# A change to a kernel

A Trainium2 kernel in Tile. Each change is traced through the code before it is run; then its result is given, and at the end why.

## The inputs

From the reference program:

~~~python
D_MODEL = 1024
BATCH = 1
SEQ = 2048
DEPTH = 1
HEAD_A = 64
N_HEADS_A = 8
C_A = N_HEADS_A * HEAD_A
R_DECAY = 64
R_ICLR = 64
R_VRES = 32
GN_EPS = HEAD_A * 1e-5
C_B = 512
CONV_W = 3
C_C = 512
POOL_WINDOWS = (2, 4, 8, 16)
N_POOL_GROUPS = 4
G_C = C_C // N_POOL_GROUPS
N_BRANCH = 3
BRANCH_W = 512
NORM_EPS = 1e-6
N_RWKV_IN = 4 * C_A + R_DECAY + R_ICLR
N_CONV_IN = 4 * C_B
N_POOL_IN = 2 * C_C
N_GATE_IN = N_BRANCH * D_MODEL
N_IN = N_RWKV_IN + N_CONV_IN + N_POOL_IN + N_GATE_IN
kernel_name = 'hybrid_rwkv7_shortconv_pool_gated_parallel'
_drawn_inputs = setup_inputs
def setup_inputs(seed: int = 0) -> dict:
    key = jax.random.key(seed)
    ks = iter(jax.random.split(key, 32))
    nrm = lambda shape, scale: scale * jax.random.normal(next(ks), shape, jnp.float32)
    uni = lambda shape, lo, hi: jax.random.uniform(next(ks), shape, jnp.float32, lo, hi)
    L = DEPTH
    Lv = DEPTH - 1
    return {
        'x': nrm((BATCH, SEQ, D_MODEL), 1.0),
        'pre_norm_w': 1.0 + nrm((L, D_MODEL), 0.1),
        'post_norm_w': 1.0 + nrm((L, D_MODEL), 0.1),
        'w_in': nrm((L, D_MODEL, N_IN), D_MODEL ** -0.5),
        'mu_shift': uni((L, N_RWKV_IN), 0.0, 1.0),
        'rwkv_w0': uni((L, C_A), -6.0, -1.0),
        'rwkv_w_up': nrm((L, R_DECAY, C_A), 0.1 * R_DECAY ** -0.5),
        'rwkv_a0': nrm((L, C_A), 0.1),
        'rwkv_a_up': nrm((L, R_ICLR, C_A), R_ICLR ** -0.5),
        'rwkv_k_k': 0.85 + nrm((L, C_A), 0.05),
        'rwkv_k_a': 1.0 + nrm((L, C_A), 0.05),
        'rwkv_r_k': nrm((L, N_HEADS_A, HEAD_A), 0.1),
        'rwkv_gn_w': 1.0 + nrm((L, C_A), 0.1),
        'rwkv_gn_b': nrm((L, C_A), 0.02),
        'vres_down': nrm((Lv, D_MODEL, R_VRES), D_MODEL ** -0.5),
        'vres_mu': uni((Lv, R_VRES), 0.0, 1.0),
        'vres_v0': nrm((Lv, C_A), 0.1),
        'vres_up': nrm((Lv, R_VRES, C_A), R_VRES ** -0.5),
        'conv_w': nrm((L, CONV_W, C_B), CONV_W ** -0.5),
        'pool_w': nrm((L, N_POOL_GROUPS, G_C, G_C), G_C ** -0.5),
        'pool_scale': 1.0 + nrm((L, C_C), 0.1),
        'w_branch': nrm((L, N_BRANCH, BRANCH_W, D_MODEL), BRANCH_W ** -0.5),
        'w_out': nrm((L, D_MODEL, D_MODEL), D_MODEL ** -0.5),
    }
def setup_inputs(seed=0):
    import zlib
    import numpy as np
    out = dict(_drawn_inputs(seed))
    spreads = {}
    factors = {'rwkv_w_up': 33.002, 'rwkv_a0': 4.165, 'rwkv_k_k': 8.262, 'rwkv_gn_b': 7.843}
    for name, (base, spread) in spreads.items():
        noise = np.random.default_rng([zlib.crc32(name.encode()), seed]).standard_normal(out[name].shape)
        drawn = base * np.exp(spread * noise) if base else spread * noise
        out[name] = __import__('jax').numpy.asarray(drawn.astype(out[name].dtype))
    for name, factor in factors.items():
        out[name] = (out[name] * factor).astype(out[name].dtype)
    return out
~~~

## The kernel

This version passes the check below.

~~~python
import math
from contextlib import ExitStack
import concourse.bass as bass
import concourse.tile as tile
from concourse import mybir
from concourse.masks import make_identity
from concourse._compat import with_exitstack
F32 = mybir.dt.float32
F32R = mybir.dt.float32r
BF16 = mybir.dt.bfloat16
AF = mybir.ActivationFunctionType
ALU = mybir.AluOpType
AX = mybir.AxisListType
PSUM = bass.MemoryType.PSUM
P = 128
D = 1024
T = 2048
TH = 1024
BLK = 512
HK = 4
OPS = ("B11", "B21", "T2", "T1", "T3", "B22", "T4")
NB = TH // BLK
KT = D // P
C_A = 512
NCT = 4
N_RWKV = 4 * C_A + 128
OFF_CONV = N_RWKV
OFF_POOL = OFF_CONV + 4 * 512
OFF_GATE = OFF_POOL + 2 * 512
GN_EPS = 64 * 1e-5
NORM_EPS = 1e-6
WINDOWS = (2, 4, 8, 16)
DECAY = math.exp(-0.5)
V_MU = 0
V_W0 = 17
V_A0 = 21
V_KK = 25
V_KA = 29
V_RK = 33
V_GNW = 37
V_GNB = 41
V_CONV = 45
V_PS = 57
V_N = 61
@with_exitstack
def trunk_kernel(ctx, tc, x, pre_norm_w, post_norm_w, w_in, mu_shift, rwkv_w0, rwkv_w_up,
                 rwkv_a0, rwkv_a_up, rwkv_k_k, rwkv_k_a, rwkv_r_k, rwkv_gn_w, rwkv_gn_b,
                 conv_w, pool_w, pool_scale, w_branch, w_out, out):
    nc = tc.nc
    pe, act, dve, pool, sp = nc.tensor, nc.scalar, nc.vector, nc.gpsimd, nc.sync
    xT = x[0]
    outT = out[0]
    w_in = w_in[0]
    w_branch = w_branch[0]
    w_out = w_out[0]
    pool_w = pool_w[0]
    cst = ctx.enter_context(tc.tile_pool(name="cst", bufs=1))
    hp_ = ctx.enter_context(tc.tile_pool(name="hT", bufs=7))
    wp = ctx.enter_context(tc.tile_pool(name="wp", bufs=3))
    wk = ctx.enter_context(tc.tile_pool(name="wk", bufs=6))
    xp = ctx.enter_context(tc.tile_pool(name="xp", bufs=3))
    rp = ctx.enter_context(tc.tile_pool(name="rp", bufs=1))
    ps = ctx.enter_context(tc.tile_pool(name="ps", bufs=4, space=PSUM))
    rD = tc.dram_tile([P, NCT, T], F32, name="rD")
    kD = tc.dram_tile([P, NCT, T], F32, name="kD")
    vD = tc.dram_tile([P, NCT, T], F32, name="vD")
    zD = tc.dram_tile([P, NCT, T], F32, name="zD")
    loraD = [tc.dram_tile([P, NCT, T], F32, name=f"lora{n}D") for n in range(2)]
    yD = [tc.dram_tile([P, NCT, T], F32, name=f"yD{n}") for n in range(3)]
    pD = tc.dram_tile([P, NCT, T], F32, name="pD")
    gD = [tc.dram_tile([KT, P, T], F32, name=f"gD{n}") for n in range(3)]
    mD = tc.dram_tile([P, KT, T], F32, name="mD")
    hD = {o: tc.dram_tile([P, HK, BLK], F32, name=f"hD{o}") for o in OPS}
    wD = {o: tc.dram_tile([P, HK, BLK], F32, name=f"wD{o}") for o in OPS if o[0] == "T"}
    hR = {(0, 0): hD["B11"], (1, 0): hD["B21"], (1, 1): hD["B22"],
          (0, 1): tc.dram_tile([P, HK, BLK], F32, name="hDB12")}
    def mm_bank():
        return ps.tile([P, BLK], F32, tag="mm", name="mm")
    def rk_bank():
        return ps.tile([P, BLK], F32, tag="rk", name="rk")
    def work(name):
        return wk.tile([P, BLK + 16], F32, tag="wk", name=name)
    def bc(ap, axis, n):
        u = ap.unsqueeze(axis)
        shape = list(u.shape)
        shape[axis] = n
        return u.to_broadcast(shape)
    def half_of(h):
        return slice(h * 64, h * 64 + 64)
    last_x, last_lo = [None], [None]
    def load_x(j, n):
        xt = rp.tile([P, D], F32, tag=("XA", "BK", "GB", "BKs")[n % 4], name="xt")
        last_x[0] = sp.dma_start(xt, xT[j * P:(j + 1) * P, :]).ins
        return xt
    ident = cst.tile([P, P], F32, name="ident")
    make_identity(nc, ident)
    mhalf = cst.tile([P, 8], F32, name="mhalf")
    pool.memset(mhalf, -0.5)
    x0 = [load_x(0, 0), load_x(4, 1)]
    prow = rp.tile([KT, P], F32, tag="sb", name="prow")
    sp.dma_start(prow, pre_norm_w[0].rearrange("(n p) -> n p", p=P))
    x0 += [load_x(1, 2), load_x(5, 3)]
    pvec = cst.tile([P, KT], F32, name="pvec")
    vec = cst.tile([P, V_N], F32, name="vec")
    def vcol(c):
        return vec[:, c:c + 1]
    def wsplit(src):
        hi = wp.tile([P, HK, P], F32R, tag="wh", name="wh")
        act.copy(hi, src)
        lo = wp.tile([P, HK, P], F32R, tag="wl", name="wl")
        pool.tensor_tensor(lo, src, hi.bitcast(F32), ALU.subtract)
        return hi, lo
    def raw_piece(src):
        w = wp.tile([P, HK, P], F32, tag="ws", name="ws", bufs=5)
        sp.dma_start(w, src)
        return w
    def w_block(w, q, c):
        return w[q * BLK:(q + 1) * BLK, c:c + P].rearrange("(k p) n -> p k n", p=P)
    def load_w(w, c):
        return [wsplit(raw_piece(w_block(w, q, c))) for q in range(w.shape[0] // BLK)]
    def in_pair(ops, c1, c2, sink):
        return pair(ops, [w_block(w_in, q, c) for c in (c1, c2) for q in range(2)], sink)
    def product(bank, wt, op, start, stop=True):
        (hi, lo), (th, tl) = wt, op
        for k in range(HK):
            pe.matmul(bank, hi[:, k, :], th[k], start=start and k == 0, stop=False, skip_group_check=True)
            pe.matmul(bank, hi[:, k, :], tl[k], start=False, stop=False, skip_group_check=True)
            pe.matmul(bank, lo[:, k, :], th[k], start=False, stop=stop and k == HK - 1, skip_group_check=True)
    sums = [pool, pool, pool, pool]
    def pair(ops, blocks, sink):
        a11, a21, a22, a12 = [raw_piece(blocks[n]) for n in (0, 2, 3, 1)]
        ba, bb = mm_bank(), mm_bank()
        product(ba, wsplit(a11), ops["B11"], True)
        p1 = work("p1")
        act.copy(p1[:, 16:], ba)
        sums[0].tensor_tensor(a11, a11, a21, ALU.subtract)
        yield
        product(bb, wsplit(a12), ops["B21"], True)
        dve.tensor_tensor(p1[:, 16:], p1[:, 16:], bb, ALU.add)
        s = wp.tile([P, HK, P], F32, tag="s", name="s", bufs=1)
        sums[1].tensor_tensor(s, a22, a11, ALU.subtract)
        sink(0, 0, p1[:, 16:], p1)
        yield
        product(ba, wsplit(s), ops["T2"], False)
        u2 = work("u2")
        act.copy(u2[:, 16:], ba)
        sums[2].tensor_tensor(a21, a21, a22, ALU.add)
        yield
        product(bb, wsplit(a21), ops["T1"], True)
        p5 = work("p5")
        act.copy(p5[:, 16:], bb)
        sums[3].tensor_tensor(a12, a12, s, ALU.subtract)
        yield
        product(ba, wsplit(a11), ops["T3"], False)
        u3 = work("u3")
        act.copy(u3[:, 16:], ba)
        dve.tensor_tensor(u3[:, 16:], u3[:, 16:], p5[:, 16:], ALU.add)
        sink(1, 1, u3[:, 16:], u3)
        yield
        product(bb, wsplit(a12), ops["B22"], False)
        dve.tensor_tensor(u2[:, 16:], u2[:, 16:], bb, ALU.add)
        sink(0, 1, u2[:, 16:], u2)
        yield
        product(ba, wsplit(a22), ops["T4"], False)
        sink(1, 0, ba, None)
        yield
    def single(ops, c, sink):
        a1, a2 = load_w(w_in, c)
        ba, bb = mm_bank(), mm_bank()
        product(ba, a1, ops["B11"], True)
        p1 = work("p1")
        act.copy(p1[:, 16:], ba)
        yield
        product(bb, a1, ops["T1"], True, False)
        yield
        product(ba, a2, ops["B21"], False)
        first = sink(0, ba)
        yield
        product(bb, a2, ops["B22"], False)
        dve.tensor_tensor(p1[:, 16:], p1[:, 16:], bb, ALU.add)
        second = sink(1, p1[:, 16:])
        yield
        yield from first
        yield from second
    def project(pieces, rhs_hi, rhs_lo, blocks):
        banks = [mm_bank() for _ in blocks]
        nk = 4 * len(pieces)
        for k in range(nk):
            hi, lo = pieces[k // 4]
            hi, lo = hi[:, k % 4, :], lo[:, k % 4, :]
            first, last = k == 0, k == nk - 1
            for bank, b in zip(banks, blocks):
                pe.matmul(bank, hi, rhs_hi(b, k), start=first, stop=False)
            for bank, b in zip(banks, blocks):
                pe.matmul(bank, hi, rhs_lo(b, k), start=False, stop=False)
            for bank, b in zip(banks, blocks):
                pe.matmul(bank, lo, rhs_hi(b, k), start=False, stop=last)
            if k % 2 == 1:
                yield
        return banks
    def new_op(o):
        hi = hp_.tile([P, HK, BLK], F32R, tag="hh", name=f"h{o}")
        lo = hp_.tile([P, HK, BLK], F32R, tag="hl", name=f"l{o}")
        return [hi[:, k, :] for k in range(HK)], [lo[:, k, :] for k in range(HK)]
    def spare_op(o):
        hi = rp.tile([P, HK, BLK], F32R, tag="XA", name=f"h{o}")
        lo = [rp.tile([P, 2, BLK], F32R, tag=t, name=f"l{o}") for t in ("BK", "GB")]
        return [hi[:, k, :] for k in range(HK)], [lo[k // 2][:, k % 2, :] for k in range(HK)]
    def fill_op(op, k, t, eng):
        act.copy(op[0][k], t)
        eng.tensor_tensor(op[1][k], t, op[0][k].bitcast(F32), ALU.subtract)
    def normalise(xs):
        ss = xp.tile([P, 4], F32, tag="ss", name="ss")
        for q, xt in enumerate(xs):
            act.activation(rk_bank(), xt, AF.Square, accum_out=ss[:, q:q + 1])
        rstd(ss)
        for xt in xs:
            dve.tensor_scalar(xt, xt, ss[:, 3:4], None, ALU.mult)
    def transposed(xt, q, o):
        bank = rk_bank()
        for k in range(HK):
            pe.transpose(bank[:, k * P:(k + 1) * P], xt[:, k * P:(k + 1) * P], ident)
        dve.tensor_tensor(o.rearrange("p (k t) -> p k t", k=HK), bank.rearrange("p (k t) -> p k t", k=HK),
                          bc(pvec[:, q * HK:(q + 1) * HK], 2, P), ALU.mult)
    LO = [pool if c == "p" else dve for c in "pdpdppddddd"]
    def first_ops(x0):
        ops = {o: (hp_.tile([P, HK, BLK], F32R, tag="hh", name=f"h{o}"),
                   hp_.tile([P, HK, BLK], F32R, tag="hl", name=f"l{o}")) for o in OPS}
        xs = dict(zip((0, 4, 1, 5), x0))
        pps = rk_bank()
        pe.transpose(pps[:, :KT], prow, ident[0:KT, 0:KT])
        dve.tensor_copy(pvec, pps[:, :KT])
        tiles = {}
        def fetch(j):
            for b in range(2):
                jj = j + 4 * b
                xt = xs[jj] if jj in xs else load_x(jj, 2 * j + b)
                tiles[j, b] = [xt[:, q * BLK:(q + 1) * BLK] for q in range(2)]
                normalise(tiles[j, b])
        fetch(0)
        for j in range(4):
            B = {}
            for b in range(2):
                for q in range(2):
                    t = flat(el("B"))
                    transposed(tiles[j, b][q], q, t)
                    B[q, b] = t
            if j < 3:
                fetch(j + 1)
            c0 = slice(j * P, (j + 1) * P)
            def put(o, t, eng):
                hi, lo = ops[o]
                t3 = t.rearrange("p (k t) -> p k t", k=HK)
                act.copy(hi[:, :, c0], t3)
                ins = eng.tensor_tensor(lo[:, :, c0], t3, hi[:, :, c0].bitcast(F32), ALU.subtract).ins
                if eng is pool:
                    last_lo[0] = ins
            t1, t2, t3, t4 = [flat(el("T")) for _ in range(4)]
            put("B11", B[0, 0], LO[0])
            LO[7].tensor_tensor(t1, B[0, 1], B[0, 0], ALU.subtract)
            put("B21", B[1, 0], LO[1])
            LO[8].tensor_tensor(t3, B[1, 1], B[0, 1], ALU.subtract)
            LO[9].tensor_tensor(t2, t3, B[0, 0], ALU.add)
            put("T2", t2, LO[2])
            put("T1", t1, LO[3])
            put("T3", t3, LO[4])
            LO[10].tensor_tensor(t4, B[1, 0], t2, ALU.subtract)
            put("B22", B[1, 1], LO[5])
            put("T4", t4, LO[6])
        return {o: ([h[:, k, :] for k in range(HK)], [l[:, k, :] for k in range(HK)]) for o, (h, l) in ops.items()}
    def stage_ops(half):
        for j in range(TH // P):
            t0 = half * TH + j * P
            b, c0 = divmod(j, BLK // P)
            xs = []
            for q in range(2):
                xt = work("xt")[:, :BLK]
                sp.dma_start(xt, xT[t0:t0 + P, q * BLK:(q + 1) * BLK])
                xs.append(xt)
            yield
            normalise(xs)
            yield
            for q in range(2):
                t = work("hB")[:, :BLK]
                transposed(xs[q], q, t)
                sp.dma_start(hR[q, b][:, :, c0 * P:(c0 + 1) * P], t.rearrange("p (k t) -> p k t", k=HK))
            yield
        yield from stage_sums(lambda q, b, k, cs: hR[q, b][:, k, cs], hD)
    def stage_sums(block, dst):
        for k in range(2 * HK):
            k, cs = k // 2, slice(k % 2 * 256, k % 2 * 256 + 256)
            B = {}
            for q in range(2):
                t = work("hB")
                for b in range(2):
                    B[q, b] = t[:, b * 256:(b + 1) * 256]
                    sp.dma_start(B[q, b], block(q, b, k, cs))
            yield
            for o, out_, a, b in (("T1", B[0, 0], B[0, 1], B[0, 0]), ("T3", B[0, 1], B[1, 1], B[0, 1]),
                                  ("T2", B[1, 1], B[1, 1], B[0, 0]), ("T4", B[1, 0], B[1, 0], B[1, 1])):
                dve.tensor_tensor(out_, a, b, ALU.subtract)
                sp.dma_start(dst[o][:, k, cs], out_)
            yield
    class Lazy(dict):
        def __init__(self, order, load, ahead):
            self.order, self.load, self.ahead = list(order), load, ahead
        def __getitem__(self, o):
            while self.order and (o in self.order or self.ahead):
                if o not in self.order and len(self) - self.index(o) > self.ahead:
                    break
                n = self.order.pop(0)
                self[n] = self.load(n)
            return super().__getitem__(o)
        def index(self, o):
            return list(self).index(o)
    early = {}
    def prefetch_op(o, ks):
        for k in ks:
            t = early[o, k] = work("hB")[:, :BLK]
            sp.dma_start(t, hD[o][:, k, :])
    def load_op(o):
        op = new_op(o)
        for k in range(HK):
            if (o, k) not in early:
                prefetch_op(o, [k])
            fill_op(op, k, early[o, k], dve)
        return op
    def rstd(ss):
        pool.tensor_tensor(ss[:, 2:3], ss[:, 0:1], ss[:, 1:2], ALU.add)
        pool.tensor_scalar(ss[:, 2:3], ss[:, 2:3], 1.0 / D, NORM_EPS, ALU.mult, ALU.add)
        pool.tensor_tensor(ss[:, 3:4], ss[:, 2:3], mhalf[:, 0:1], ALU.pow)
    def rwkv_cols(half, c, b, val):
        t0 = half * TH + b * BLK
        pm = work("pm")
        dve.tensor_copy(pm[:, 0:1], shc[:, c:c + 1])
        act.activation(pm[:, 1:BLK + 1], val, AF.Copy, scale=vcol(V_MU + c))
        dve.tensor_copy(shc[:, c:c + 1], pm[:, BLK:BLK + 1])
        sh = pm[:, 0:BLK]
        dve.scalar_tensor_tensor(sh, val, omu[:, c:c + 1], sh, ALU.mult, ALU.add)
        kind, i = divmod(c, NCT)
        if kind == 4:
            act.activation(sh[0:64], sh[0:64], AF.Tanh)
            return sh
        if kind == 3:
            sh = silu2(sh)
        sp.dma_start((rD, kD, vD, zD)[kind][:, i, t0:t0 + BLK], sh)
    def rwkv_pair(half, h, c):
        later = []
        def sink(e, b, val, _):
            if (e, b) == (1, 1):
                later.append(val)
                return
            rwkv_cols(half, c + e, b, val)
            if e == 1:
                rwkv_cols(half, c + 1, 1, later[0])
        yield from in_pair(h, c * P, (c + 1) * P, sink)
    def rwkv_single(half, h, c):
        up = wp.tile([P, HK, P], F32, tag="ws", name="up", bufs=5)
        for n, w in enumerate((rwkv_w_up, rwkv_a_up)):
            sp.dma_start(up[half_of(n)], w[0].rearrange("k (i n) -> k i n", i=NCT))
        uh, ul = wsplit(up)
        def sink(b, val):
            t0 = half * TH + b * BLK
            sh = rwkv_cols(half, c, b, val)
            th, tl = [wp.tile([P, HK, P], F32R, tag=t, name=t).rearrange("p k n -> p (k n)") for t in ("wh", "wl")]
            act.copy(th, sh)
            dve.tensor_tensor(tl, sh, th.bitcast(F32), ALU.subtract)
            def products():
                for n, bias in enumerate((hw0, ha0)):
                    ns = half_of(n)
                    for i in range(NCT):
                        bank = mm_bank()
                        pe.matmul(bank, uh[ns, i, :], th[ns], start=True, stop=False)
                        pe.matmul(bank, uh[ns, i, :], tl[ns], start=False, stop=False)
                        pe.matmul(bank, ul[ns, i, :], th[ns], start=False, stop=True)
                        o = work("lo")[:, :BLK]
                        act.activation(o, bank, AF.Tanh, bias=bias[:, i:i + 1], scale=0.5)
                        sp.dma_start(loraD[n][:, i, t0:t0 + BLK], o)
                    yield
            return products()
        yield from single(h, c * P, sink)
    def el(name):
        return rp.tile([P, 8, 65], F32, tag="e", name=name, bufs=10)
    def flat(t):
        return t.rearrange("p a b -> p (a b)")[:, :BLK]
    def it(t):
        return flat(t).rearrange("p (i t) -> p i t", i=NCT)
    def ct(t):
        return flat(t).rearrange("p (a t) -> p a t", t=64)
    def c4(ap):
        return ap.rearrange("p (i c) t -> p i c t", c=2)
    def rwkv_group(g):
        t0 = g * P
        r, k, v, sw, ta = el("r"), el("k"), el("v"), el("sw"), el("ta")
        for t, d in ((k, kD), (sw, loraD[0]), (ta, loraD[1]), (v, vD), (r, rD)):
            sp.dma_start(it(t), d[:, :, t0:t0 + P])
        yield 1
        kk, sq = el("kk"), el("sq")
        dve.tensor_tensor(it(kk), it(k), bc(vec[:, V_KK:V_KK + 4], 2, P), ALU.mult)
        act.activation(flat(sq), flat(kk), AF.Square)
        yield 1
        bs = rk_bank()
        for i in range(NCT):
            pe.matmul(bs[:, 2 * i:2 * i + 2], it(sq)[:, i], blockones[:, 0:P:64], start=True, stop=True)
        bv = rk_bank()
        for i in range(NCT):
            pe.transpose(bv[:, i * P:(i + 1) * P], it(v)[:, i], ident)
        bvv = bv.rearrange("p (i h v) -> p h i v", i=NCT, h=2)
        dve.tensor_scalar(flat(sw), flat(sw), 1.0, None, ALU.add)
        S = el("S")
        dve.tensor_tensor_scan(flat(S), smask, flat(sw), 0.0, ALU.mult, ALU.add)
        m = rp.tile([P, 3, 8], F32, tag="gst", name="gst")
        rs = m[:, 2]
        rc = rs.rearrange("p (i c) -> p i c", c=2)
        bsv = bs[:, :8].rearrange("p (i h) -> p i h", h=2)
        for c in range(2):
            for h in range(2):
                dve.tensor_scalar(rc[half_of(h), :, c], bsv[half_of(c), :, h], 1e-24, None, ALU.max)
        dve.reciprocal(rs, rs)
        EG, EN = el("EG"), el("EN")
        pool.memset(EG[:, :, 0:1], 1.0)
        act.activation(EG[:, :, 1:65], ct(S), AF.Exp, scale=-0.5 * DECAY)
        act.activation(ct(EN), ct(S), AF.Exp, scale=0.5 * DECAY)
        for c in range(2):
            for h in range(2):
                for kind in range(2):
                    act.copy(stk[c][kind][half_of(1 - h), h], bvv[half_of(c), h])
        yield 1
        f = el("f")
        for i in range(NCT):
            dve.tensor_scalar(it(f)[:, i], it(ta)[:, i], hka[:, i:i + 1], hkb[:, i:i + 1], ALU.mult, ALU.add)
        dve.tensor_tensor(flat(f), flat(f), flat(k), ALU.mult)
        BK = rp.tile([P, 2 * NCT, P], F32, tag="BK", name="BK")
        for h in range(2):
            hs = half_of(h)
            dve.tensor_tensor(BK[hs, :, half_of(1 - h)], ct(f)[hs], ct(EN)[hs], ALU.mult)
        dve.scalar_tensor_tensor(flat(ta), flat(ta), 1.0, flat(kk), ALU.add, ALU.mult)
        for h in range(2):
            hs = half_of(h)
            dve.scalar_tensor_tensor(BK[hs, :, hs], ct(ta)[hs], 0.5, ct(EN)[hs], ALU.mult, ALU.mult)
        XA = rp.tile([P, 2, NCT, 2, P], F32, tag="XA", name="XA")
        for h in range(2):
            hs = half_of(h)
            x4 = XA[hs, h].rearrange("p i c t -> p i (c t)").rearrange("p i (b t) -> p i b t", t=64)
            dve.scalar_tensor_tensor(x4[:, :, 1:3], c4(ct(kk))[hs], -1.0, c4(EG[:, :, 0:64])[hs], ALU.mult, ALU.mult)
            dve.tensor_tensor(x4[:, :, 0:4:3], c4(ct(r))[hs], c4(EG[:, :, 1:65])[hs], ALU.mult)
        for i in range(NCT):
            dve.scalar_tensor_tensor(it(r)[:, i], it(r)[:, i], qrk[:, i:i + 1], it(f)[:, i], ALU.mult, ALU.mult)
        yield 3
        GB = rp.tile([P, NCT, 2, P], F32, tag="GB", name="GB")
        for c in range(2):
            for h in range(2):
                hs, os_ = half_of(h), half_of(1 - h)
                bg = rk_bank()
                for i in range(NCT):
                    pe.matmul(bg[:, i * P:(i + 1) * P], BK[hs, 2 * i + c, :],
                              XA[hs, h, i, c, :], start=True, stop=True)
                g3 = bg.rearrange("p (i t) -> p i t", i=NCT)
                dve.tensor_tensor(GB[hs, :, c, :], g3[hs], bc(gmask[hs, c * 64:c * 64 + P], 1, NCT), ALU.mult)
                dve.tensor_tensor(XA[os_, h, :, c, :], g3[os_], bc(gmask[os_, c * 64:c * 64 + P], 1, NCT), ALU.mult)
            yield 1
        gn = GB.rearrange("p i c t -> p i (c t)")[:, :, 64:192].rearrange("p i (c t) -> p i c t", c=2)
        dve.tensor_tensor(gn, gn, bc(rc, 3, 64), ALU.mult)
        nd = tc.dram_tile([4, 2 * NCT, 32, 32], F32, name=f"nd{g}")
        for q in range(4):
            b2 = q % 2
            for c in range(2):
                sp.dma_start(nd[q].rearrange("(i c) s t -> s i c t", c=2)[:, :, c],
                             gn[q * 32:q * 32 + 32, :, c, b2 * 32:b2 * 32 + 32])
        BKs = rp.tile([P, 2, 2 * NCT, 64], F32, tag="BKs", name="BKs")
        for n in range(2):
            bt = rk_bank()
            for a in range(NCT):
                pe.transpose(bt[:, a * P:a * P + P], BK[:, n * NCT + a, :], ident)
            act.copy(BKs[:, :, n * NCT:(n + 1) * NCT], bt.rearrange("p (a h k) -> p h a k", a=NCT, h=2))
            yield 1
        bb = rk_bank()
        pe.matmul(bb, blockones, flat(r), start=True, stop=True)
        dve.tensor_tensor(flat(v), bb, flat(v), ALU.mult)
        ndf = nd.rearrange("q a s t -> (q a) s t")
        NBt = rp.tile([P, 16, 16], F32, tag="BK", name="NB")
        for u in range(2):
            us = slice(u * 16, u * 16 + 16)
            for g2 in range(2):
                sp.dma_start(NBt[(2 * u + g2) * 32:(2 * u + g2) * 32 + 32], ndf[:, us, us])
        for q in range(4):
            sp.dma_start(LT[q * 32:q * 32 + 16, :, 16:32], nd[q][:, 0:16, 16:32].rearrange("a s t -> s a t"))
        Tt = rp.tile([P, 8, 16], F32, tag="sa", name="Tt")
        tmp = rp.tile([P, 8, 16], F32, tag="sb", name="Ttmp")
        act.copy(Tt, tinit)
        for j in range(15):
            n = 15 - j
            dve.tensor_tensor(tmp[:, :, :n], bc(NBt[:, j, j + 1:], 1, 8), bc(Tt[:, :, j], 2, n), ALU.mult)
            dve.tensor_tensor(Tt[:, :, j + 1:], Tt[:, :, j + 1:], tmp[:, :, :n], ALU.add)
        tdf = td.rearrange("q a s t -> (q a) s t")
        for u in range(2):
            for g2 in range(2):
                c0 = u * 16 + g2 * 8
                sp.dma_start(tdf[:, c0:c0 + 8, u * 16:u * 16 + 16], Tt[(2 * u + g2) * 32:(2 * u + g2) * 32 + 32])
        quads = [(slice(q * 32, q * 32 + 32), slice(q % 2 * 32, q % 2 * 32 + 32)) for q in range(4)]
        for q, (qs, bs_) in enumerate(quads):
            sp.dma_start(TT[qs, :, bs_], td[q].rearrange("a s t -> s a t"))
        yield 8
        Td = rp.tile([P, 2 * NCT, 64], F32, tag="BK", name="Td")
        dve.transpose(Td.rearrange("p a t -> p (a t)"), TT.rearrange("p a t -> p (a t)"))
        bx = rk_bank()
        bxv = bx[:, :256].rearrange("p (a t) -> p a t", a=8)
        byv = bx[:, 256:].rearrange("p (a t) -> p a t", a=8)
        for q, (qs, bs_) in enumerate(quads):
            for a in range(2 * NCT):
                pe.matmul(bxv[qs, a], LT[qs, a], Td[qs, a, bs_], start=True, stop=True, tile_position=(q * 32, q * 32))
        X = rp.tile([P, 2 * NCT, 32], F32, tag="sb", name="X")
        act.copy(X, bxv)
        yield 1
        for q, (qs, bs_) in enumerate(quads):
            for a in range(2 * NCT):
                pe.matmul(byv[qs, a], X[qs, a], TT[qs, a, bs_], start=True, stop=True, tile_position=(q * 32, q * 32))
        for q, (qs, bs_) in enumerate(quads):
            o = TT[q * 32:q * 32 + 16, :, q % 2 * 32 + 16:q % 2 * 32 + 32]
            i_ = byv[q * 32:q * 32 + 16, :, 16:32]
            if q % 2:
                act.copy(o, i_)
            else:
                dve.tensor_copy(o, i_)
        T1 = rp.tile([P, 2 * NCT, 32], F32, tag="sc", name="T1")
        for h in range(2):
            s0 = slice(h * 64, h * 64 + 32)
            dve.transpose(T1[s0].rearrange("p a t -> p (a t)"), TT[s0, :, 0:32])
        yield 1
        b1 = rk_bank()
        b1v = b1[:, :256].rearrange("p (a t) -> p a t", a=8)
        b2v = b1[:, 256:].rearrange("p (a t) -> p a t", a=8)
        M1 = rp.tile([P, 2 * NCT, 32], F32, tag="sb", name="M1")
        lowr = [(slice(h * 64, h * 64 + 32), slice(h * 64 + 32, h * 64 + 64)) for h in range(2)]
        for h, (s0, s1) in enumerate(lowr):
            for a in range(2 * NCT):
                pe.matmul(b1v[s1, a], gn[s0, a // 2, a % 2, 32:64], T1[s0, a], start=True, stop=True,
                          tile_position=(h * 64, h * 64 + 32))
            act.copy(M1[s1], b1v[s1])
        yield 1
        for h, (s0, s1) in enumerate(lowr):
            for a in range(2 * NCT):
                pe.matmul(b2v[s0, a], M1[s1, a], TT[s1, a, 32:64], start=True, stop=True,
                          tile_position=(h * 64 + 32, h * 64))
            act.copy(TT[s0, :, 32:64], b2v[s0])
        yt = el("yt")
        y4 = flat(yt).rearrange("p (i h v) -> p h i v", i=NCT, h=2)
        by = [rk_bank().rearrange("p (c i v) -> p c i v", c=2, i=NCT) for _ in range(2)]
        ec = c4(EG)[:, :, :, 64]
        for c in range(2):
            SV, UV = stk[c]
            SN = stk[1 - c][0]
            bu = rk_bank()
            u3 = bu[:, :256].rearrange("p (i v) -> p i v", i=NCT)
            s3 = bu[:, 256:].rearrange("p (i v) -> p i v", i=NCT)
            for i in range(NCT):
                for h in range(2):
                    pe.matmul(by[h][:, c, i], XA[:, h, i, c, :], SV[:, h, i], start=c == 0 and i == 0,
                              stop=False, skip_group_check=True)
            R = rp.tile([P, NCT, 64], F32, tag="sa", name="R")
            for h in range(2):
                act.copy(R[half_of(h)], by[h][half_of(1 - c), c])
            yield 1
            for i in range(NCT):
                for h in range(2):
                    hs = half_of(h)
                    pe.matmul(u3[hs, i], TT[hs, 2 * i + c], R[hs, i], start=True, stop=True)
            for h in range(2):
                hs = half_of(h)
                dve.tensor_tensor(UV[hs, h], u3[hs], bc(rc[hs, :, c], 2, 64), ALU.mult)
            yield 1
            for i in range(NCT):
                for h in range(2):
                    pe.matmul(s3[half_of(h), i], BKs[:, h, 2 * i + c], UV[:, h, i], start=True, stop=True)
            tS = rp.tile([P, NCT, 64], F32, tag="sc", name="tS")
            for h in range(2):
                hs = half_of(h)
                dve.tensor_tensor(tS[hs], s3[hs], SV[hs, h], ALU.add)
                dve.tensor_tensor(SN[hs, h], tS[hs], bc(ec[hs, :, c], 2, 64), ALU.mult)
            yield 1
            for i in range(NCT):
                for h in range(2):
                    hs = half_of(h)
                    pe.matmul(by[h][half_of(c), c, i], GB[hs, i, c, c * 64:c * 64 + 64], UV[hs, h, i], start=False,
                              stop=True, skip_group_check=True)
            for h in range(2):
                act.copy(y4[half_of(c), h], by[h][half_of(c), c])
        dve.tensor_reduce(m[:, 0], ct(yt), AX.X, ALU.add)
        dve.tensor_scalar(m[:, 0], m[:, 0], -1.0 / 64, None, ALU.mult)
        d, q = yt, el("q")
        dve.tensor_tensor(ct(d), ct(d), bc(m[:, 0], 2, 64), ALU.add)
        act.activation(flat(q), flat(d), AF.Square)
        dve.tensor_reduce(m[:, 1], ct(q), AX.X, ALU.add)
        dve.tensor_scalar(m[:, 1], m[:, 1], 1.0 / 64, GN_EPS, ALU.mult, ALU.add)
        pool.tensor_tensor(m[:, 2], m[:, 1], mhalf, ALU.pow)
        dve.tensor_tensor(ct(d), ct(d), bc(m[:, 2], 2, 64), ALU.mult)
        y, z = el("y"), el("z")
        sp.dma_start(it(z), zD[:, :, t0:t0 + P])
        yield 4
        bt = rk_bank()
        for i in range(NCT):
            pe.transpose(bt[:, i * P:(i + 1) * P], it(d)[:, i], ident)
        for i in range(NCT):
            act.activation(it(y)[:, i], bt[:, i * P:(i + 1) * P], AF.Identity,
                           bias=qgb[:, i:i + 1], scale=qgw[:, i:i + 1])
        dve.tensor_tensor(flat(y), flat(y), flat(v), ALU.add)
        pool.tensor_tensor(flat(y), flat(y), flat(z), ALU.mult)
        sp.dma_start(yD[0][:, :, t0:t0 + P], it(y))
        yield 1
    def silu2(val):
        t = work("silu")[:, :BLK]
        act.activation(t, val, AF.Tanh, scale=0.5)
        dve.scalar_tensor_tensor(t, t, 1.0, val, ALU.add, ALU.mult)
        return t
    def conv_tile(half, h, i):
        def col(n):
            return OFF_CONV + n * 512 + i * P
        got, ys = {}, {}
        def conv(e, b, val, _):
            got[e, b] = val
            for b in range(NB):
                if b in ys or (0, b) not in got or (1, b) not in got or (b == 1 and 0 not in ys):
                    continue
                c, u = got[0, b], got[1, b]
                cu = work("cu")
                dve.tensor_copy(cu[:, 0:2], cvc[:, i, :])
                dve.tensor_tensor(cu[:, 2:BLK + 2], c, u, ALU.mult)
                dve.tensor_copy(cvc[:, i, :], cu[:, BLK:BLK + 2])
                act.activation(c, cu[:, 2:BLK + 2], AF.Copy, scale=qcv[:, 8 + i:9 + i])
                dve.scalar_tensor_tensor(c, cu[:, 1:BLK + 1], qcv[:, 4 + i:5 + i], c, ALU.mult, ALU.add)
                dve.scalar_tensor_tensor(c, cu[:, 0:BLK], qcv[:, i:i + 1], c, ALU.mult, ALU.add)
                ys[b] = c
        yield from in_pair(h, col(1), col(2), conv)
        done = []
        def gated(e, b, val, _):
            dve.tensor_tensor(ys[b], ys[b], silu2(val) if e else val, ALU.mult)
            done.append(b)
            if done.count(b) == 2:
                t0 = half * TH + b * BLK
                sp.dma_start(yD[1][:, i, t0:t0 + BLK], ys[b])
        yield from in_pair(h, col(0), col(3), gated)
    def pool_tile(half, h, i):
        w = WINDOWS[i]
        def sink(e, b, val, u):
            t0 = half * TH + b * BLK
            if e:
                sp.dma_start(yD[2][:, i, t0:t0 + BLK], silu2(val))
                return
            dve.tensor_copy(u[:, 0:16], plc[:, i, :])
            dve.tensor_copy(plc[:, i, :], u[:, BLK:])
            bufs = [work("win0"), work("win1")]
            step, cur, n = 1, u, 0
            while step < w:
                o = bufs[n % 2]
                x0 = 2 * step - 1
                dve.tensor_tensor(o[:, x0:], cur[:, x0:], cur[:, x0 - step:BLK + 16 - step], ALU.add)
                cur = o
                step *= 2
                n += 1
            pl = bufs[n % 2]
            o = 0
            if half == 0 and b == 0:
                cnt = xp.tile([P, 16], F32, tag="cnt", name="cnt", bufs=1)
                pool.memset(cnt, 1.0 / w)
                for t in range(w - 1):
                    pool.memset(cnt[:, t:t + 1], 1.0 / (t + 1))
                dve.tensor_tensor(pl[:, 0:16], cur[:, 16:32], cnt, ALU.mult)
                dve.tensor_tensor(pl[:, 0:16], pl[:, 0:16], u[:, 16:32], ALU.subtract)
                o = 16
            dve.scalar_tensor_tensor(pl[:, o:BLK], cur[:, 16 + o:], 1.0 / w, u[:, 16 + o:], ALU.mult, ALU.subtract)
            sp.dma_start(pD[:, i, t0:t0 + BLK], pl[:, :BLK])
        yield from in_pair(h, OFF_POOL + i * P, OFF_POOL + 512 + i * P, sink)
    def mix_pooled(half):
        for i in range(NCT):
            pw = work("pw")[:, :P]
            sp.dma_start(pw, pool_w[i])
            pwh = wp.tile([P, P], F32R, tag="pwh", name="pwh", bufs=1)
            act.copy(pwh, pw)
            pwl = wp.tile([P, P], F32R, tag="pwl", name="pwl", bufs=1)
            pool.tensor_tensor(pwl, pw, pwh.bitcast(F32), ALU.subtract)
            for b in range(NB):
                t0 = half * TH + b * BLK
                pl = work("pl")[:, :BLK]
                sp.dma_start(pl, pD[:, i, t0:t0 + BLK])
                yield
                ph = wk.tile([P, BLK + 16], F32R, tag="wk", name="ph")[:, :BLK]
                act.copy(ph, pl)
                pr = pl.bitcast(F32R)
                dve.tensor_tensor(pr, pl, ph.bitcast(F32), ALU.subtract)
                yield
                bk = mm_bank()
                pe.matmul(bk, pwh, ph, start=True, stop=False)
                pe.matmul(bk, pwh, pr, start=False, stop=False)
                pe.matmul(bk, pwl, ph, start=False, stop=True)
                z = work("z")[:, :BLK]
                sp.dma_start(z, yD[2][:, i, t0:t0 + BLK])
                dve.scalar_tensor_tensor(z, bk, qps[:, i:i + 1], z, ALU.mult, ALU.mult)
                sp.dma_start(yD[2][:, i, t0:t0 + BLK], z)
                yield
    def gate_pair(half, h, n, d):
        def sink(e, b, val, tile_):
            t = work("gate")[:, :BLK] if tile_ is None else val
            act.activation(t, val, AF.Tanh, scale=0.5)
            t0 = half * TH + b * BLK
            sp.dma_start(gD[n][d + e, :, t0:t0 + BLK], t)
        yield from in_pair(h, OFF_GATE + n * D + d * P, OFF_GATE + n * D + (d + 1) * P, sink)
    def load_y(half, n, b):
        op = spare_op("y") if half and (n, b) == (1, 1) else new_op(f"y{n}")
        for i in range(NCT):
            t0 = half * TH + b * BLK
            y = more("ya") if half else work("ya")[:, :BLK]
            sp.dma_start(y, yD[n][:, i, t0:t0 + BLK])
            fill_op(op, i, y, dve)
        return op
    def more(name):
        return flat(el(name))
    def merge_tile(half, ys, d):
        acc = [None] * NB
        for n in (1, 2, 0):
            y = [ys[n, b] for b in range(NB)]
            gs = []
            for b in range(NB):
                t0 = half * TH + b * BLK
                gt = work("g")
                sp.dma_start(gt[:, :BLK], gD[n][d, :, t0:t0 + BLK])
                gs.append(gt[:, :BLK])
            banks = yield from project(load_w(w_branch[n], d * P), lambda b, k: y[b][0][k],
                                       lambda b, k: y[b][1][k], (0, 1))
            for b, bank in enumerate(banks):
                dve.scalar_tensor_tensor(gs[b], gs[b], 1.0, bank, ALU.add, ALU.mult)
                if acc[b] is None:
                    acc[b] = gs[b]
                else:
                    pool.tensor_tensor(acc[b], acc[b], gs[b], ALU.add)
        for b in range(NB):
            t0 = half * TH + b * BLK
            sp.dma_start(mD[:, d, t0:t0 + BLK], acc[b])
    def wo_block(q, b, k, cs):
        r0 = q * BLK + k * P
        return w_out[r0:r0 + P, b * BLK + cs.start:b * BLK + cs.stop]
    def load_wo(o):
        op = spare_op("w") if o == "T2" else new_op(o)
        for k in range(HK):
            t = more("wo")
            if o[0] == "T":
                sp.dma_start(t, wD[o][:, k, :])
            else:
                sp.dma_start(t, wo_block(int(o[1]) - 1, int(o[2]) - 1, k, slice(0, BLK)))
            fill_op(op, k, t, dve)
        return op
    def out_pair(ops, post, j):
        xs, vals = {}, {}
        ss = [xp.tile([P, 4], F32, tag="ss", name="so") for _ in range(2)]
        for e in range(2):
            for b in range(2):
                xs[e, b] = more("xr")
                sp.dma_start(xs[e, b], xT[(j + e) * P:(j + e + 1) * P, b * BLK:(b + 1) * BLK])
        def sink(e, b, val, _):
            vals[e, b] = val
            act.activation(rk_bank(), val, AF.Square, accum_out=ss[e][:, b:b + 1])
            if (e, 1 - b) not in vals:
                return
            rstd(ss[e])
            for b in range(2):
                es = slice(b * BLK, (b + 1) * BLK)
                val = vals[e, b]
                o = val if (e, b) != (1, 0) else work("o")[:, :BLK]
                dve.scalar_tensor_tensor(o, val, ss[e][:, 3:4], post[:, es], ALU.mult, ALU.mult)
                dve.tensor_tensor(xs[e, b], xs[e, b], o, ALU.add)
                sp.dma_start(outT[(j + e) * P:(j + e + 1) * P, es], xs[e, b])
        def m_block(q, e):
            return mD[:, q * HK:(q + 1) * HK, (j + e) * P:(j + e + 1) * P]
        yield from pair(ops, [m_block(q, e) for e in range(2) for q in range(2)], sink)
    class Side:
        def __init__(self, gen, rate):
            self.gen, self.rate = gen, rate
            self.credit = self.pause = 0.0
            self.done = False
        def advance(self):
            self.credit += self.rate
            while self.credit >= self.pause and not self.done:
                self.credit -= self.pause
                try:
                    n = next(self.gen)
                    self.pause = 1 if n is None else n
                except StopIteration:
                    self.done = True
        def finish(self):
            for _ in self.gen:
                pass
            self.done = True
    def groups(gs):
        for g in gs:
            yield from rwkv_group(g)
    def run(gen, *sides):
        for _ in gen:
            for side in sides:
                side.advance()
    def first_proj(half, h, *sides):
        for c in (4, 6, 0, 2, 8, 10, 12, 14):
            if c == 0:
                run(rwkv_single(half, h, 16), *sides)
            if half == 0 and c == 4:
                with tc.issue_after(last_x[0]), tc.issue_after(last_lo[0]):
                    run(rwkv_pair(half, h, c), *sides)
            else:
                run(rwkv_pair(half, h, c), *sides)
    ops = first_ops(x0)
    vrow = rp.tile([P, P], F32, tag="sa", name="vrow")
    pool.memset(vrow, 0.0)
    for col, n, src in ((V_MU, 17, mu_shift[0]), (V_W0, 4, rwkv_w0[0]),
                        (V_A0, 4, rwkv_a0[0]), (V_KK, 4, rwkv_k_k[0]), (V_KA, 4, rwkv_k_a[0]),
                        (V_RK, 4, rwkv_r_k[0].rearrange("h d -> (h d)")), (V_GNW, 4, rwkv_gn_w[0]),
                        (V_GNB, 4, rwkv_gn_b[0]), (V_CONV, 12, conv_w[0].rearrange("j c -> (j c)")),
                        (V_PS, 4, pool_scale[0])):
        sp.dma_start(vrow[col:col + n, :], src.rearrange("(n p) -> n p", p=P))
    vps = rk_bank()
    pe.transpose(vps[:, :P], vrow, ident)
    dve.tensor_copy(vec, vps[:, :V_N])
    dvec = cst.tile([P, 61], F32, name="dvec")
    used = [0]
    def derived(c, n, s1, s2):
        t = dvec[:, used[0]:used[0] + n]
        used[0] += n
        dve.tensor_scalar(t, vec[:, c:c + n], s1, s2, ALU.mult, ALU.add)
        return t
    omu = derived(V_MU, 17, -1.0, 1.0)
    hw0 = derived(V_W0, 4, 0.5, 0.0)
    ha0 = derived(V_A0, 4, 0.5, 0.0)
    hka = derived(V_KA, 4, 0.5, 0.0)
    hkb = derived(V_KA, 4, -0.5, 1.0)
    qgw = derived(V_GNW, 4, 0.25, 0.0)
    qgb = derived(V_GNB, 4, 0.25, 0.0)
    qcv = derived(V_CONV, 12, 0.25, 0.0)
    qps = derived(V_PS, 4, 0.25, 0.0)
    qrk = derived(V_RK, 4, 0.25, 0.0)
    blockones = cst.tile([P, P], F32, name="blockones")
    pool.memset(blockones, 0.0)
    pool.memset(blockones[0:64, 0:64], 1.0)
    pool.memset(blockones[64:128, 64:128], 1.0)
    gmask = cst.tile([P, 3 * 64], BF16, name="gmask")
    pool.memset(gmask, 1.0)
    for h in range(2):
        for part, base in ((0, 0), (1, -1), (2, 0)):
            sl = gmask[h * 64:h * 64 + 64, part * 64:part * 64 + 64]
            pool.affine_select(out=sl, in_=sl, pattern=[[1, 64]], compare_op=ALU.is_ge, fill=0.0,
                               base=base, channel_multiplier=-1)
    smask = cst.tile([P, BLK], BF16, name="smask")
    pool.memset(smask, 1.0)
    pool.memset(smask.rearrange("p (c t) -> p c t", t=64)[:, :, 0:1], 0.0)
    tinit = cst.tile([P, 8, 16], BF16, name="tinit")
    pool.memset(tinit, 0.0)
    for q in range(4):
        sl = tinit[q * 32:q * 32 + 32]
        pool.affine_select(out=sl, in_=sl, pattern=[[-1, 8], [1, 16]], compare_op=ALU.not_equal,
                           fill=1.0, base=-8 * (q % 2), channel_multiplier=0)
    LT = cst.tile([P, 2 * NCT, 32], F32, name="LT")
    pool.memset(LT, 0.0)
    shc = cst.tile([P, 17], F32, name="shc")
    pool.memset(shc, 0.0)
    cvc = cst.tile([P, NCT, 2], F32, name="cvc")
    pool.memset(cvc, 0.0)
    plc = cst.tile([P, NCT, 16], F32, name="plc")
    pool.memset(plc, 0.0)
    stk = [[cst.tile([P, 2, NCT, 64], F32, name=f"stk{c}{k}") for k in range(2)] for c in range(2)]
    pool.memset(stk[0][0], 0.0)
    TT = cst.tile([P, 2 * NCT, 64], F32, name="TT")
    pool.memset(TT, 0.0)
    td = tc.dram_tile([4, 2 * NCT, 32, 32], F32, name="td")
    sp.dma_start(td.rearrange("q a s t -> (q a s t)").rearrange("(p f) -> p f", p=P), LT.rearrange("p a t -> p (a t)"))
    h = ops
    first_proj(0, h)
    stage = Side(stage_ops(1), 41 / 55)
    for half in range(2):
        atoms = 168 + (60 if half == 0 else 8 * 6 - 12)
        side = Side(groups(range(half * 8, half * 8 + 8)), 8 * 32 / (atoms * 1.0))
        for i in range(NCT):
            run(conv_tile(half, h, i), side)
        for i in range(NCT):
            run(pool_tile(half, h, i), side)
        mix = Side(mix_pooled(half), 25 / 84 if half else 25 / 60)
        if half:
            stage = Side(stage_sums(wo_block, wD), 16 / 60)
        for n in (1, 2, 0):
            for d in range(0, KT, 2):
                if half == 0 and n == 0 and d == KT - 2:
                    stage.finish()
                    prefetch_op("B11", range(2))
                run(gate_pair(half, h, n, d), side, stage, *([mix] if half else []))
        if half == 0:
            stage.finish()
            h = Lazy(OPS, load_op, 1)
            first_proj(1, h, side, mix)
            side.finish()
        mix.finish()
        stage.finish()
    for half in range(2):
        ys = Lazy([(n, b) for n in (1, 2, 0) for b in range(NB)], lambda o: load_y(half, *o), 2)
        for d in range(KT):
            run(merge_tile(half, ys, d), side)
        if half == 0:
            side.finish()
    wo = Lazy(OPS, load_wo, 1)
    sums[:] = [dve] * 4
    post = rp.tile([P, D], F32, tag="BKs", name="post")
    sp.dma_start(post, post_norm_w[0].partition_broadcast(P))
    for j in range(0, T // P, 2):
        run(out_pair(wo, post, j))
_INS = ["x", "pre_norm_w", "post_norm_w", "w_in", "mu_shift", "rwkv_w0", "rwkv_w_up", "rwkv_a0", "rwkv_a_up",
        "rwkv_k_k", "rwkv_k_a", "rwkv_r_k", "rwkv_gn_w", "rwkv_gn_b", "conv_w", "pool_w", "pool_scale",
        "w_branch", "w_out"]
def kernel(**inputs):
    import numpy as _np
    import concourse.bacc as _bacc
    from concourse.bass_utils import run_bass_kernel_spmd as _run
    nc = _bacc.Bacc("TRN2", target_bir_lowering=False, num_devices=1)
    arrays, args = {}, []
    for name in _INS:
        a = _np.ascontiguousarray(inputs[name])
        arrays[f"in_{name}"] = a
        args.append(nc.dram_tensor(f"in_{name}", a.shape, mybir.dt.from_np(a.dtype), kind="ExternalInput").ap())
    args.append(nc.dram_tensor("out", (1, T, D), F32, kind="ExternalOutput").ap())
    with tile.TileContext(nc) as tc:
        trunk_kernel(tc, *args)
    r = _run(nc, [arrays], core_ids=[0])
    return r.results[0]["out"]
~~~

## The check

Each version is built for the chip and then run in the instruction-level simulator with its race detector on. The run must end, and the outputs must be finite and agree with the reference within bounds. A version can fail by a data race, a semaphore race, a deadlock, NaN or inf, wrong values, a read of memory that it has not written, or a refusal by the build. The simulator fills memory that was never written with NaN and refuses most reads of bytes that still belong to an earlier tile. Tile gives a tile its slot at its first write; tiles of one tag take their slots in the order in which the code first writes them, while other ready work may be reordered; a deadlock over slots is found when the kernel is built.

## Change 1, to the kernel above

~~~diff
--- before.py
+++ after.py
@@ -543,23 +543,20 @@
                 pe.matmul(b2v[s0, a], M1[s1, a], TT[s1, a, 32:64], start=True, stop=True,
                           tile_position=(h * 64 + 32, h * 64))
             act.copy(TT[s0, :, 32:64], b2v[s0])
-        yt = el("yt")
-        y4 = flat(yt).rearrange("p (i h v) -> p h i v", i=NCT, h=2)
-        by = [rk_bank().rearrange("p (c i v) -> p c i v", c=2, i=NCT) for _ in range(2)]
+        by = rk_bank()
+        by4 = by.rearrange("p (i h v) -> p i h v", i=NCT, h=2)
         ec = c4(EG)[:, :, :, 64]
         for c in range(2):
             SV, UV = stk[c]
             SN = stk[1 - c][0]
-            bu = rk_bank()
-            u3 = bu[:, :256].rearrange("p (i v) -> p i v", i=NCT)
-            s3 = bu[:, 256:].rearrange("p (i v) -> p i v", i=NCT)
+            br = rk_bank()
+            r3 = br[:, :256].rearrange("p (i v) -> p i v", i=NCT)
+            u3 = br[:, 256:].rearrange("p (i v) -> p i v", i=NCT)
             for i in range(NCT):
                 for h in range(2):
-                    pe.matmul(by[h][:, c, i], XA[:, h, i, c, :], SV[:, h, i], start=c == 0 and i == 0,
-                              stop=False, skip_group_check=True)
+                    pe.matmul(r3[half_of(h), i], XA[:, h, i, c, 64 - c * 64:128 - c * 64], SV[:, h, i], start=True, stop=True)
             R = rp.tile([P, NCT, 64], F32, tag="sa", name="R")
-            for h in range(2):
-                act.copy(R[half_of(h)], by[h][half_of(1 - c), c])
+            act.copy(R, r3)
             yield 1
             for i in range(NCT):
                 for h in range(2):
@@ -569,6 +566,8 @@
                 hs = half_of(h)
                 dve.tensor_tensor(UV[hs, h], u3[hs], bc(rc[hs, :, c], 2, 64), ALU.mult)
             yield 1
+            bS = rk_bank()
+            s3 = bS[:, :256].rearrange("p (i v) -> p i v", i=NCT)
             for i in range(NCT):
                 for h in range(2):
                     pe.matmul(s3[half_of(h), i], BKs[:, h, 2 * i + c], UV[:, h, i], start=True, stop=True)
@@ -580,15 +579,14 @@
             yield 1
             for i in range(NCT):
                 for h in range(2):
-                    hs = half_of(h)
-                    pe.matmul(by[h][half_of(c), c, i], GB[hs, i, c, c * 64:c * 64 + 64], UV[hs, h, i], start=False,
-                              stop=True, skip_group_check=True)
-            for h in range(2):
-                act.copy(y4[half_of(c), h], by[h][half_of(c), c])
-        dve.tensor_reduce(m[:, 0], ct(yt), AX.X, ALU.add)
+                    hs, y = half_of(h), by4[half_of(c), i, h]
+                    pe.matmul(y, XA[:, h, i, c, c * 64:c * 64 + 64], SV[:, h, i], start=True, stop=False)
+                    pe.matmul(y, GB[hs, i, c, c * 64:c * 64 + 64], UV[hs, h, i], start=False, stop=True)
+        by3 = by.rearrange("p (a v) -> p a v", a=8)
+        dve.tensor_reduce(m[:, 0], by3, AX.X, ALU.add)
         dve.tensor_scalar(m[:, 0], m[:, 0], -1.0 / 64, None, ALU.mult)
-        d, q = yt, el("q")
-        dve.tensor_tensor(ct(d), ct(d), bc(m[:, 0], 2, 64), ALU.add)
+        d, q = el("d"), el("q")
+        dve.tensor_tensor(ct(d), by3, bc(m[:, 0], 2, 64), ALU.add)
         act.activation(flat(q), flat(d), AF.Square)
         dve.tensor_reduce(m[:, 1], ct(q), AX.X, ALU.add)
         dve.tensor_scalar(m[:, 1], m[:, 1], 1.0 / 64, GN_EPS, ALU.mult, ALU.add)
~~~

### Trace

1. The hunks, in order.
 - Head of the state loop: `yt` (tag "e") and `y4` go. The two `by` banks (tag "rk") become one `by` with view `by4` [p, i, h, v]. `bu` becomes `br`, with `r3` in columns 0:256 and `u3` in 256:512.
 - First matmuls: eight products of `XA` half-slices with `SV` go into `r3`. One `act.copy(R, r3)` replaces two copies.
 - `s3` moves to its own rk bank `bS`.
 - Output: each (i, h) gets a pair of matmuls into `by4[half_of(c), i, h]`. The copies to `yt` go.
 - Tail: `tensor_reduce` and the mean subtraction read `by3` from PSUM, and `d` becomes a fresh `el("d")`.

2. Which halves of `XA` hold what? `x4` splits (c t) into four blocks of 64. Blocks 1 and 2 take the `kk` product, blocks 0 and 3 take the `r` product. So c=0 has r in 0:64 and kk in 64:128, while c=1 has kk in 0:64 and r in 64:128. The old `R` took `by[h][half_of(1 - c), c]`, which is kk. The new slice `64 - c * 64:128 - c * 64` gives 64:128 at c=0 and 0:64 at c=1, again kk. The output slice `c * 64:c * 64 + 64` gives 0:64 and 64:128, which is r. The gram values in the other partition half use the same columns. Both slices select the intended values.

3. Shapes of `r3`. The stationary operand is [128, 64], the moving one `SV[:, h, i]` is [128, 64], and the output is 64 partitions at 0 or 64 by 64 columns. The old `R[half_of(h)]` held rows t on head h's partitions, and `r3[half_of(h), i]` lands there directly. `R` is [128, 4, 64] and so is `r3`, fully written by 4 x 2 matmuls before the copy. The column tile at 64 with K=128 has the same form as the `s3` products.

4. Does `u3` disturb `r3` or meet a reader in bank `br`? `u3` matmuls read `R`, so they start after the ACT copy of `r3` has completed. Their `start=True` clears bits only, and `r3` is finished by then. `u3` for h=0 uses rows 0:64 and partitions 0:64, for h=1 rows 64:128 and partitions 64:128, so the quadrants differ. DVE reads `u3` through the dependency on each half; Tile's bank tracking orders that read against PE. `s3` is in another bank. No conflict here.

5. Accumulation in `by`. Trip c=0, i=0, h=0: the K=128 matmul with `start=True` clears quadrants 0 and 1, writes columns 0:64 and sets their bits. The next matmul, `GB[hs, ...]` with `start=False`, adds on those columns. Trip i=0, h=1 clears the same quadrants again, but columns 0:64 are already complete and the data stay. Middle trip i=2, h=0 writes columns 256:320. Last trip i=3, h=1 writes 448:512. At c=1 the same goes to partitions 64:128, quadrants 2 and 3. No group is open when another starts, so the dropped `skip_group_check` finds each group closed by `stop=True`. All 128 x 512 words are written before the reduction.

6. Is the later read of `SV` still the old state? At c=0 `SV` is `stk[0][0]` and `SN` is `stk[1][0]`; the `SN` write does not touch `SV`. At c=1 `SV` is `stk[1][0]` and `SN` is `stk[0][0]`, again distinct. The next group's copies into `stk` come later in program order and wait as write-after-read. `XA` lives longer, to the last output matmul, but `GB` was already held to that point. The values match the old sum.

7. Row tiles. The old code gave h=0 and h=1 separate banks; the new one sends K=64 matmuls on rows 0:64 and 64:128 into one bank and the same two quadrants. Can these overlap? The Trainium skill's PSUM page says two TensorE writes from different row tiles of one tiling mode into one bank x quadrant collide. The sequence is K=128, K=64 at row 0, K=128, K=64 at row 64, K=128. Between any two K=64 matmuls of different rows stands a K=128 matmul that needs every row group, so the two cannot be side by side in the array. The Trainium skill's TensorE page also says matmuls start and complete in program order. Whether a checker compares the two K=64 matmuls without regard to the one between them is not shown by the printed lines. This is the riskiest place; the array argument closes it, with a remainder.

8. K=128 directly followed by K=64 on a subset of its rows, accumulating to the same words: the rows overlap, so they are not independent row tiles, and the writes land in issue order. The bit is set by the first before the second arrives.

9. Slots of tag "rk", four. `by` takes its slot at its first write, after `br` and `bS` of c=0. It is held across c=1 while `br` and `bS` of c=1 need slots: three at most, against four. Side users such as `normalise` and `transposed` hold banks briefly, and their readers do not need `by`. The old code held two `by` plus `bu`, also three. No cycle.

10. Slots of tag "e", ten. `yt` was first written at the end of c=0; `d` is first written after the loop, before `q`, `y` and `z`. The order among the remaining tiles is unchanged and `d` occupies its slot for less time. No new pressure.

11. Tail layout. `by4` is (i h v), so `by3` with a=8 has a = 2i+h, the layout `ct(yt)` had through `y4`. Partitions are c*64+t as before, and the transpose of `it(d)` still gets the same matrix. The reduction reads one PSUM tensor, and the `tensor_tensor` has one PSUM and one SBUF input, which VectorE allows. `ct(d)` is 512 columns, all written; `flat(q)` reads only those.

12. Names. `y4` and `yt` have no remaining use. The local `y` inside the loop is replaced by `y, z = el("y"), el("z")` before `it(y)` is used. `hs` is set in the tuple assignment before `UV[hs, h, i]`.

13. Weighing. The arithmetic, bits, slots and operand rules close. The riskiest new access is the alternating K=64 row tiles into the single `by` bank; the intervening `pe.matmul(y, XA[:, h, i, c, ...], ...)` on all 128 rows closes it. The forecast is a pass, with a PSUM conflict report as the main alternative.

Verdict before the run: it passes the check (chance of passing: 80 in 100).

### Result

The version failed with a data race.

~~~text
PsumBankConflict: PSUM bank conflict (core 0): PE WRITE(rk_2717) and the earlier PE WRITE(rk_2717) both use PSUM bank 1, partitions 0-31, and nothing orders them: the earlier instruction is PE instruction #1253 and engine PE is only synchronized with PE instructions through #1237. PSUM collision: two Tensor Engine matmuls from different row tiles (stationary operands at SBUF partitions 0 and 64, tiling mode 64x64) write the same PSUM bank quadrant (partitions 0-63 and 0-63) without ordering. The PE array runs different row tiles of one tiling mode concurrently; on trn2 this is NRT error 1004 (PSUM_COLLISION) at 4 or more fp32 columns per matmul and silently wrong sums at 1-2 columns.
Prior Instruction I-2830 :  PE Matmult out=[dt.float32@rk_2717_set:[[512, 64], [1, 64]]] in=[dt.float32@stk01_492_set:[[512, 64], [1, 64]], dt.float32@GB_2213_set:[[1024, 64], [1, 64]]] start_tensor_calc=False stop_tensor_calc=True tile_size=(64, 64) tile_position=(0, 0) 
Current Instruction I-2832 :  PE Matmult out=[dt.float32@rk_2717_set+64:[[512, 64], [1, 64]]] in=[dt.float32@stk01_492_set+33024:[[512, 64], [1, 64]], dt.float32@GB_2213_set+65536:[[1024, 64], [1, 64]]] start_tensor_calc=False stop_tensor_calc=True tile_size=(64, 64) tile_position=(64, 0) 
~~~

## Trying a fix

Step 7 names the place. I-2830 and I-2832 are its `GB` products at i=0, c=0 from row tiles 0 and 64, into columns 0 and 64 of `rk_2717`; the check does not take the full-row matmul between them as ordering them. Each head's row tile needs its own output bank.

~~~diff
--- before.py
+++ after.py
@@ -544,6 +544,5 @@
                           tile_position=(h * 64 + 32, h * 64))
             act.copy(TT[s0, :, 32:64], b2v[s0])
-        by = rk_bank()
-        by4 = by.rearrange("p (i h v) -> p i h v", i=NCT, h=2)
+        by = [rk_bank()[:, :256].rearrange("p (i v) -> p i v", i=NCT) for _ in range(2)]
         ec = c4(EG)[:, :, :, 64]
         for c in range(2):
@@ -580,12 +579,13 @@
             for i in range(NCT):
                 for h in range(2):
-                    hs, y = half_of(h), by4[half_of(c), i, h]
+                    hs, y = half_of(h), by[h][half_of(c), i]
                     pe.matmul(y, XA[:, h, i, c, c * 64:c * 64 + 64], SV[:, h, i], start=True, stop=False)
                     pe.matmul(y, GB[hs, i, c, c * 64:c * 64 + 64], UV[hs, h, i], start=False, stop=True)
-        by3 = by.rearrange("p (a v) -> p a v", a=8)
-        dve.tensor_reduce(m[:, 0], by3, AX.X, ALU.add)
+        for h in range(2):
+            dve.tensor_reduce(m[:, 0, h:8:2], by[h], AX.X, ALU.add)
         dve.tensor_scalar(m[:, 0], m[:, 0], -1.0 / 64, None, ALU.mult)
         d, q = el("d"), el("q")
-        dve.tensor_tensor(ct(d), by3, bc(m[:, 0], 2, 64), ALU.add)
+        for h in range(2):
+            dve.tensor_tensor(ct(d)[:, h:8:2], by[h], bc(m[:, 0, h:8:2], 2, 64), ALU.add)
         act.activation(flat(q), flat(d), AF.Square)
         dve.tensor_reduce(m[:, 1], ct(q), AX.X, ALU.add)
~~~

Each output bank now receives K=64 writes from one row tile only. The tail still reads PSUM directly and interleaves heads as a = 2i+h. Two `by` banks plus `br` and `bS` need at most four rk slots, and `br` is released by readers that do not need `bS`, so no slot cycle forms. The stepped tail views and the mixed K=128 and K=64 accumulation are the remaining risks; both look sound. Chance of passing: 88 in 100.

The patched version passed the check.

The run confirms that giving each head's products their own `by` bank ends the conflict, and that the tail views and rk slots fit; the patched version was not run on a chip. The patch cures the fault by removing the shared bank. The try's sentence that each row tile needs its own output bank is stricter than the rule: an order between the two writes would also meet it. It gives up the change's single output bank and its single reduction and mean subtraction. The reads from PSUM, `r3` and the separate `bS` stay. No hunk was tested alone.

## Why change 1 failed

The rule stands in the message and in the Trainium skill's PSUM page: different row tiles of one tiling mode may not write one bank and quadrant at once, and software must order them. Disjoint columns do not help. Before the change, `by[h]` gave each head, and so each row tile of the `GB` products, a bank of its own.

Whether this pair harms a chip is unclear. By the code a K=128 matmul (`XA`, `SV`) is issued between the two, and the run does not show what that sequence does on a chip. The message names error 1004 for concurrent row tiles.

The trace in hindsight. Step 7 went wrong. It found the exact place, then closed it with "a K=128 matmul that needs every row group, so the two cannot be side by side in the array". That is an inference. The PSUM page it cites leaves the synchronization between different row tiles to software. In-order start and completion does not exclude overlap either: the TensorE page shows matmuls of different row tiles starting about 4 ns apart.

The printed code showed the risk. The passing kernel kept `by[h]` in two banks, so the `GB[hs, ...]` products of h=0 and h=1 never shared one, and both operands are sliced by `hs`. The step left "a remainder" about the checker, yet step 13 restated the place as closed.

Steps 2 and 5 hold on recount. Step 6 is thin: at c=1 `SN` is `stk[0][0]`, which the c=0 output matmuls now read late, and Tile's dependency on that tile is what orders the write.

To carry over. When a change merges PSUM banks, check whether matmuls from different row tiles of one tiling mode now write the same bank and quadrant with nothing ordering them. Distinct columns do not help, and the check does not take a full-row matmul issued between them as synchronization.
